# A change to a kernel

A Trainium2 kernel in Tile. Each change is traced through the code before it is run; then its result is given, and at the end why.

## The inputs

From the reference program:

~~~python
D_MODEL = 1024
BATCH = 1
SEQ = 1024
DEPTH = 1
GRID_W = 64
CTX_LEN = 256
N_HEADS = 8
HEAD_DIM = 64
ATTN_W = N_HEADS * HEAD_DIM
WIN_ROWS_MAX = 8
WIN_COLS = 16
FOURIER_GROUPS = 4
FOURIER_GROUP_DIM = 64
FOURIER_W = FOURIER_GROUPS * FOURIER_GROUP_DIM
CONV_W = 256
CONV_K = 31
N_BRANCHES = 3
NORM_EPS = 1e-6
IN_SIZES = (ATTN_W,) * 4 + (FOURIER_W,) * 2 + (CONV_W,) * 3 + (D_MODEL,) * N_BRANCHES
IN_W = sum(IN_SIZES)
kernel_name = 'hybrid_natten_fourier_conformer_prefix_block'
_drawn_inputs = setup_inputs
def setup_inputs(seed: int = 0) -> dict:
    key = jax.random.key(seed)
    ks = jax.random.split(key, 20)
    def nrm(k, shape, s):
        return jax.random.normal(k, shape, jnp.float32) * s
    return {
        'x': nrm(ks[0], (BATCH, SEQ, D_MODEL), 1.0),
        'c': nrm(ks[1], (BATCH, D_MODEL), 1.0),
        'ctx': nrm(ks[2], (BATCH, CTX_LEN, D_MODEL), 1.0),
        'c_ctx': nrm(ks[3], (D_MODEL,), 1.0),
        'w_mod': nrm(ks[4], (DEPTH, D_MODEL, 3 * D_MODEL), 0.5 * D_MODEL ** -0.5),
        'b_mod': nrm(ks[5], (DEPTH, 3 * D_MODEL), 0.01),
        'g_pre': 1.0 + nrm(ks[6], (DEPTH, D_MODEL), 0.02),
        'g_post': 1.0 + nrm(ks[7], (DEPTH, D_MODEL), 0.02),
        'w_in': nrm(ks[8], (DEPTH, D_MODEL, IN_W), D_MODEL ** -0.5),
        'rpb': nrm(ks[9], (DEPTH, N_HEADS, 2 * WIN_ROWS_MAX - 1, 2 * WIN_COLS - 1), 0.5),
        'w_four': nrm(ks[10], (DEPTH, FOURIER_W, FOURIER_W), FOURIER_W ** -0.5),
        'conv_dw': nrm(ks[11], (DEPTH, CONV_K, CONV_W), CONV_K ** -0.5),
        'conv_db': nrm(ks[12], (DEPTH, CONV_W), 0.01),
        'conv_ln_g': 1.0 + nrm(ks[13], (DEPTH, CONV_W), 0.02),
        'conv_ln_b': nrm(ks[14], (DEPTH, CONV_W), 0.01),
        'w_pw': nrm(ks[15], (DEPTH, CONV_W, CONV_W), CONV_W ** -0.5),
        'p_attn': nrm(ks[16], (DEPTH, ATTN_W, D_MODEL), ATTN_W ** -0.5),
        'p_four': nrm(ks[17], (DEPTH, FOURIER_W, D_MODEL), FOURIER_W ** -0.5),
        'p_conv': nrm(ks[18], (DEPTH, CONV_W, D_MODEL), CONV_W ** -0.5),
        'w_out': nrm(ks[19], (DEPTH, D_MODEL, D_MODEL), D_MODEL ** -0.5),
    }
def setup_inputs(seed=0):
    import zlib
    import numpy as np
    out = dict(_drawn_inputs(seed))
    spreads = {}
    factors = {'b_mod': 5.172,
     'g_pre': 6.523,
     'g_post': 25.982,
     'rpb': 5.323,
     'conv_db': 50.985,
     'conv_ln_g': 39.654,
     'conv_ln_b': 64.0}
    for name, (base, spread) in spreads.items():
        noise = np.random.default_rng([zlib.crc32(name.encode()), seed]).standard_normal(out[name].shape)
        drawn = base * np.exp(spread * noise) if base else spread * noise
        out[name] = jnp.asarray(drawn.astype(out[name].dtype))
    for name, factor in factors.items():
        out[name] = (out[name] * factor).astype(out[name].dtype)
    return out
~~~

## The kernel

This version passes the check below. Parts that the changes do not touch are left out, as marked.

~~~python
import math
from contextlib import ExitStack
import numpy as np
import concourse.bass as bass
import concourse.tile as tile
from concourse import mybir
from concourse._compat import with_exitstack
from concourse.masks import make_identity
F32 = mybir.dt.float32
F32R = mybir.dt.float32r
BF16 = mybir.dt.bfloat16
AF = mybir.ActivationFunctionType
ALU = mybir.AluOpType
PSUM = bass.MemoryType.PSUM
DRAM = bass.MemoryType.DRAM
P = 128
D = 1024
T = 1024
TC = 256
KT = D // P
EPS = 1e-6
OFF = 1.0e30
BIG = 3.0e38
GW = 64
ROWS = T // GW
CONV_K = 31
PADL = CONV_K // 2
RPB_R0 = 5
RPB_ROWS = 26
RPB_PITCH = 32
# ... lines 31 to 33 left out
COL_BSH, COL_BSC, COL_GPRE, COL_C, COL_DB, COL_LG, COL_LB, COL_DW = 0, 8, 16, 24, 40, 42, 44, 46
NCOL = COL_DW + 2 * CONV_K
def dap(ap, offset, dims):
    return bass.AP(tensor=ap.tensor, offset=ap.offset + offset, ap=dims)
def f32(ap):
    return ap.bitcast(F32)
@with_exitstack
def block_kernel(ctx: ExitStack, tc: tile.TileContext, x, ctxt, wmodp, wgate,
# ... lines 42 to 44 left out
    def after(later, earlier):
        tc.add_manual_dep(later.ins, earlier.ins.name,
                          mybir.DependencyInfo(mybir.DependencyClass.NoSync, mybir.DependencyReason.DATA),
                          reason="issue order")
    def pools(stack, **kw):
        return stack.enter_context(tc.tile_pool(reuse_waits="tile", **kw))
    dpool = ctx.enter_context(tc.tile_pool(name="dpool", bufs=1, space=DRAM))
    vd = dpool.tile([T + TC, D], F32, name="vd")
    fcd = dpool.tile([8, P, T], F32, name="fcd")
    thd = dpool.tile([16, P, T], F32, name="thd")
    wsd = dpool.tile([8, P, 1024], F32, name="wsd")
    cst = ctx.enter_context(tc.tile_pool(name="cst", bufs=1))
    wp = ctx.enter_context(tc.tile_pool(name="wp", bufs=2))
    hstack = ctx.enter_context(ExitStack())
    hp = pools(hstack, name="hp", bufs=1)
    colt = cst.tile([P, NCOL], F32, name="colt")
    sp.dma_start(colt, cols)
    ident = cst.tile([P, P], F32, name="ident")
    make_identity(nc, ident)
    mhalf = cst.tile([P, 1], F32, name="mhalf")
    pool.memset(mhalf, -0.5)
    ones = cst.tile([P, P], F32, name="ones")
    pool.memset(ones, 1.0)
    hb = cst.tile([P, 4], F32, name="hb")
    dve.tensor_scalar(out=hb, in0=colt[:, COL_LG:COL_LG + 4], scalar1=0.5, scalar2=None, op0=ALU.mult)
    hh = [hp.tile([P, T], F32R, tag=f"hh{k}", name=f"hh{k}") for k in range(KT)]
    hl = [hp.tile([P, T], F32R, tag=f"hl{k}", name=f"hl{k}") for k in range(KT)]
    def split(src, hi, lo, lo_eng=None):
        return act.copy(hi, src), (lo_eng or pool).tensor_tensor(out=lo, in0=src, in1=f32(hi), op=ALU.subtract)
    wq = []
    held = []
    state = {"raw": 0, "spl": 0, "grain": 2}
    def wreq(ap, k, n, parts=1, lo=None):
        wq.append([ap, k, n, None, None, None, parts, lo])
        return len(wq) - 1
    def emit_raw(i):
        while state["raw"] <= min(i, len(wq) - 1):
            e = wq[state["raw"]]
            t = wp.tile([P, e[1], e[2]], F32, tag="raw", bufs=2, name=f"raw{state['raw']}")
            sp.dma_start(t, e[0])
            e[3] = t
            state["raw"] += 1
    def emit_split(i):
        while state["spl"] <= min(i, len(wq) - 1):
# ... lines 89 to 94 left out
            e[4] = wp.tile([P, e[1], e[2]], F32R, tag="whi", name=f"whi{j}")
            e[5] = wp.tile([P, e[1], e[2]], F32R, tag="wlo", name=f"wlo{j}")
# ... lines 97 to 103 left out
    def wget(i):
        emit_split(i)
        emit_raw(i + 1)
        emit_split(i + 1)
        emit_raw(i + 2)
        return wq[i][4], wq[i][5]
    def wcol(c0, parts=1):
        return wreq(w_in[:, c0:c0 + P].rearrange("(k p) c -> p k c", p=P), KT, P, parts)
    def mm3(ps, wh, wl, mh, ml, start, stop, **kw):
        pe.matmul(ps, wh, mh, start=start, stop=False, **kw)
        pe.matmul(ps, wh, ml, start=False, stop=False, **kw)
        pe.matmul(ps, wl, mh, start=False, stop=stop, **kw)
    def tokens_half(pm, wh, wl, half):
        ps = pm.tile([P, 512], F32, tag="m", name="ps")
        s = slice(half * 512, half * 512 + 512)
        for k in range(KT):
            mm3(ps, wh[:, k], wl[:, k], hh[k][:, s], hl[k][:, s], k == 0, k == KT - 1)
            if (k + 1) % state["grain"] == 0 and k < KT - 1:
                yield None
        yield ps
    def run(gen):
        ps = None
        for v in gen:
            if v is not None:
                ps = v
        return ps
    def wv(ch, kk):
        return wreq(w_in[kk * 512:(kk + 1) * 512, V0 + ch * 256:V0 + ch * 256 + 256]
                    .rearrange("(k p) c -> p k c", p=P), 4, 256, 2, [pool,dve])
    def wdft(m, ch):
        return wreq(m[:, ch * 256:(ch + 1) * 256].rearrange("(k p) c -> p k c", p=P), 4, 256, 2, None)
# ... lines 135 to 152 left out
    i_p = [0] * 8
    plan = [["s0", "q1"], ["k2", "q2"], ["k3", "q3"], ["g2", "g3"]]
    for what in sum(plan, []) + ["s1"]:
        n = int(what[1])
# ... lines 157 to 181 left out
    H = (slice(0, 512), slice(512, 1024))
    def wide(tag, name):
        return wp.tile([P, KT, P], F32, tag=tag, name=name).rearrange("p k c -> p (k c)")
    sct = p0.tile([P, KT, 32], F32, name="sct")
    pool.memset(sct, 0.0)
    cth2 = p0.tile([P, 2 * KT], F32, name="cth2")
# ... lines 188 to 192 left out
    sel = p0.tile([P, 2], F32, name="sel")
# ... lines 194 to 200 left out
    mods = [cst.tile([P, 2, KT], F32, name=f"mods{v}") for v in range(2)]
    sv, av, svc, avc = mods[0][:, 0], mods[0][:, 1], mods[1][:, 0], mods[1][:, 1]
    def mod_load(a):
        for kk in range(KT // 2):
            t = wts[a, kk] = pz.tile([P, D], F32, tag="wmod", name="wt", bufs=8)
            sp.dma_start(t, wmodp[(a * KT // 2 + kk) * P:(a * KT // 2 + kk + 1) * P, :])
    def mod_rows(a):
        mps[a] = (ps0.tile([P, 512], F32, tag="c2_1", name="mps", bufs=1) if a < 2 else
                  pst0.tile([P, 512], F32, tag="tp", name="mps"))
        for k in range(KT):
            j = 32 * (k % 4)
            pe.matmul(mps[a][j:j + 32], sct[:, k], wts[a, k // 2][:, k % 2 * 512:k % 2 * 512 + 512],
                      start=k < 4, stop=k >= 4)
        r = mrow[a] = p0.tile([P, 512], F32, tag="mrow", name="mrow", bufs=1)
        act.copy(r, mps[a])
    def mod_cols(a):
        r = mrow[a]
        ps = pst0.tile([P, 4, 2], F32, tag="tp", name="mc")
        for q in range(4):
            pe.matmul(ps[:, q], r[:, q * P:(q + 1) * P], sel, start=True, stop=True)
        ks = slice(2 * a, 2 * a + 2)
        for v in range(2):
            dve.tensor_tensor(out=mods[v][:, :, ks], in0=ps.rearrange("p (s q) v -> p s q v", s=2)[:, :, :, v],
                              in1=colt[:, 0:2 * KT].rearrange("p (s k) -> p s k", s=2)[:, :, ks], op=ALU.add)
            dve.tensor_tensor(out=mods[v][:, 1, ks], in0=mods[v][:, 1, ks],
                              in1=colt[:, COL_GPRE + 2 * a:COL_GPRE + 2 * a + 2], op=ALU.mult)
    def norm_load(src, i, pl):
        xt = pl.tile([P, D], F32, tag=f"x{i}", name=f"x{i}")
        sp.dma_start(xt, src[i * P:(i + 1) * P, :])
        return xt
    def norm_scale(xt, pl, jp, jtag, eng=None):
        jk = jp.tile([P, D], F32, tag=jtag, name="sq", bufs=1)
        ms = pl.tile([P, 1], F32, tag="ms", name="ms", bufs=3)
# ... lines 234 to 236 left out
        else:
            ss = pl.tile([P, 1], F32, tag="ss", name="ss", bufs=3)
            act.activation(jk, xt, AF.Square, accum_out=ss)
            dve.tensor_scalar(out=ms, in0=ss, scalar1=1.0 / D, scalar2=EPS, op0=ALU.mult, op1=ALU.add)
        rs = pl.tile([P, 1], F32, tag="rs", name="rs", bufs=3)
# ... lines 242 to 246 left out
    def w0_load(k):
        w0[k] = [pz.tile([P, 384], F32, tag="w0r", name="wr", bufs=4)]
        sp.dma_start(w0[k][0], w_in[k * P:(k + 1) * P, CA0:CA0 + 384])
    def w0_split(k, lo=None):
        w0[k] += [pz.tile([P, 384], F32R, tag=f"w0{x}", name=f"w0{x}", bufs=4) for x in "hl"]
        split(*w0[k], lo)
    xT = {}
    def turn_bank(k, h):
        tag = {2: "c0_1", 3: "c1_1", 4: "c0_0", 5: "c1_0", 6: "c0_1", 7: "c1_1"}.get(k) if h == 0 else None
        return (ps0.tile([P, 512], F32, tag=tag, name="tp", bufs=1) if tag else
                pst0.tile([P, 512], F32, tag="tp", name="tp"))
    def turn_out(k, tp, eng):
        xT[k, 0] = p0.tile([P, 512], F32, name=f"xT{k}")
        if eng is act:
            act.copy(xT[k, 0], tp)
        else:
            dve.tensor_copy(xT[k, 0], tp)
    def turn(k, h, eng=None):
        tp = turn_bank(k, h)
        for i in range(4):
            pe.transpose(tp[:, i * P:(i + 1) * P], xts[h * 4 + i][:, k * P:(k + 1) * P], ident)
        if h == 0:
            turn_out(k, tp, eng)
        else:
            xT[k, h] = tp
            h_part(k, h)
    def h_part(k, h):
        src, t = xT[k, h], pz.tile([P, 512], F32, tag="h32", name="h32", bufs=3)
        act.activation(hh[k][:, H[h]], src, AF.Identity, scale=av[:, k:k + 1], bias=sv[:, k:k + 1])
        dve.tensor_scalar(out=t, in0=src, scalar1=av[:, k:k + 1], scalar2=sv[:, k:k + 1], op0=ALU.mult, op1=ALU.add)
        dve.tensor_tensor(out=hl[k][:, H[h]], in0=t, in1=f32(hh[k][:, H[h]]), op=ALU.subtract)
    def c_part(k, h):
        _, wh, wl = w0[k]
        if k == 0:
            for c in range(3):
                c_ps[c][h] = ps0.tile([P, 512], F32, tag=f"c{c}_{h}", name=f"c{c}_{h}", bufs=1)
# ... lines 283 to 290 left out
    def scales(i, eng=None):
        return norm_scale(xts[i], p0, p0 if eng is None else pz, "sq" if eng is None else "junk", eng)
# ... lines 293 to 388 left out
    UE, UW = 529, 1060
    u = [cv.tile([P, UW], F32, name=f"u{c}") for c in range(2)]
    cacc = [cva.tile([P, T + 2], F32, name=f"cacc{c}") for c in range(2)]
# ... lines 392 to 395 left out
    def glu(c, h, ca, cb):
        th = gt.tile([P, 512], F32, tag="gth", name="th")
        act.activation(th, cb, AF.Tanh, scale=0.5)
        dst = u[c].rearrange("p (r x) -> p r x", r=2)[:, :, 7 + 256 * h:263 + 256 * h]
        th, ca = (v.rearrange("p (x r) -> p r x", r=2) for v in (th, ca))
        dve.scalar_tensor_tensor(out=dst, in0=th, scalar=1.0, in1=ca, op0=ALU.add, op1=ALU.mult)
    dwt = colt[:, COL_DW:COL_DW + 2 * CONV_K]
    dve.tensor_scalar(out=dwt, in0=dwt, scalar1=0.5, scalar2=None, op0=ALU.mult)
    def wk(c, k):
        return dwt[:, c * CONV_K + k:c * CONV_K + k + 1]
    wsum2 = cv.tile([P, 2, 16], F32, name="wsum2")
# ... lines 407 to 410 left out
    cb_ = cv.tile([P, 512], F32, name="cb_")
    def fir(acc, src, ws, n, first=None):
        for k, w in enumerate(ws):
            v = src[:, k:k + n]
            if k > 0:
                tc.keep_in_program_order(dve.scalar_tensor_tensor(
                    out=acc, in0=v, scalar=w, in1=acc, op0=ALU.mult, op1=ALU.add))
            elif first is None:
                after(dve.tensor_scalar(out=acc, in0=v, scalar1=w, scalar2=None, op0=ALU.mult), ctx_scaled[-1])
            else:
                dve.scalar_tensor_tensor(out=acc, in0=v, scalar=w, in1=first, op0=ALU.mult, op1=ALU.subtract)
            yield
# ... lines 423 to 426 left out
        yield from fir(pa, ue, [wk(c, k) for k in range(0, CONV_K, 2)], 513)
        yield from fir(cb_, uo, [wk(c, k) for k in range(1, CONV_K, 2)], 512)
# ... lines 429 to 437 left out
    ca1 = [cv.tile([P, 512], F32, name=f"ca1{h}") for h in range(2)]
# ... lines 439 to 441 left out
    def conv_all():
        for c in range(2):
            yield from conv_gen(c)
    conv = conv_all()
    def taps(n):
        for _ in range(n):
            next(conv, None)
# ... lines 449 to 452 left out
    kctx = [kcp.tile([P, 2, TC], F32R, name=f"kctx{p}") for p in range(4)]
    bx = ExitStack()
    hcp = pools(bx, name="hcp", bufs=1)
    ch_ = [hcp.tile([P, TC], F32R, name=f"ch{k}") for k in range(KT)]
    cl_ = [hcp.tile([P, TC], F32R, name=f"cl{k}") for k in range(KT)]
    yf = [hcp.tile([P, T], F32, name=f"yf{m}") for m in range(2)]
    fa = pools(bx, name="fa", bufs=1)
    uts = [fa.tile([P, T], F32, tag=f"fold{c}", name=f"ut{c}") for c in range(2)]
# ... lines 461 to 465 left out
    def defer(n, f):
        if now[0] is None:
            f()
        else:
            later.append((now[0] + n, f))
    def put_k(dst, ps, s):
        for h_, (a, b) in enumerate(((0, 64), (64, 0))):
            act.activation(dst[a:a + 64, h_, s], ps[a:a + 64], AF.Copy, scale=-0.125)
            def low(h_=h_, a=a, b=b):
                dve.scalar_tensor_tensor(out=dst[b:b + 64, h_, s], in0=ps[a:a + 64], scalar=-0.125,
                                         in1=f32(dst[a:a + 64, h_, s]), op0=ALU.mult, op1=ALU.subtract)
            defer(1 + h_, low)
    def gate_tile(wi, pmx, tmp, pre, post):
        wh, wl = wget(wi)
        for h in range(2):
# ... lines 481 to 483 left out
            th = tmp.tile([P, 512], F32, tag="gth", name="th")
            act.activation(th, ps, AF.Tanh, scale=0.5)
            s = slice(h * 512, h * 512 + 512)
            def gate(th=th, ps=ps, s=s):
                dve.scalar_tensor_tensor(out=th, in0=th, scalar=1.0, in1=ps, op0=ALU.add, op1=ALU.mult)
                pool.tensor_tensor(out=post(s), in0=pre(s), in1=th, op=ALU.mult)
            defer(1, gate)
            yield
    def col_tile(wi, use):
        wh, wl = wget(wi)
        for h in range(2):
            for v in tokens_half(pm, wh, wl, h):
                if v is not None:
                    use(h, v)
                yield
    vcount = []
    def vtag():
        vcount.append(0)
        i = len(vcount) % 4
        return {"tag": "vs", "bufs": 2} if i < 2 else {"tag": ("e32", "o32")[i - 2], "bufs": 1}
    def value_part(ch, wi, tiles):
        wh, wl = wget(i_v[ch][wi])
        for t in range(10):
# ... lines 507 to 515 left out
            if wi == 1 and t % 2 == 1:
                for i in range(2):
                    vs = hb2["p"].tile([P, 2, 4, 64], F32R, **vtag(), name="vs")
# ... lines 519 to 523 left out
    def context_keys(p):
        wh, wl = wget(i_kc[p])
        ps = pm.tile([P, 256], F32, tag="m", name="ps")
        for k in range(KT):
            mm3(ps, wh[:, k], wl[:, k], ch_[k], cl_[k], k == 0, k == KT - 1)
            if k == 3:
                yield
        put_k(kctx[p], ps, slice(0, TC))
        yield
    def dft_part(ch, i, eo):
        wh, wl = wget(i_dft[ch][i])
        eo.append(pm.tile([P, 2, 256], F32, tag="m", name="eo"))
# ... lines 536 to 542 left out
        for m in range(2):
            pse, pso = eo[0][:, m], eo[1][:, m]
            es = b2.tile([P, 256], F32, tag="es", name="es")
# ... lines 546 to 554 left out
    def put_th(row):
        def use(h, v):
            th = gt.tile([P, 512], F32, tag="gth", name="th")
            act.activation(th, v, AF.Tanh, scale=0.5)
            sp.dma_start(thd[row][:, h * 512:h * 512 + 512], th)
        return use
    hb2 = {}
    def main_b():
# ... lines 563 to 565 left out
        for what in border:
            n = int(what[1])
            if what[0] == "v":
                if what[2] == "0":
                    tiles = [pm.tile([P, 2, 256], F32, tag="m", name="ps") for _ in range(5)]
# ... lines 571 to 583 left out
    def adv(n):
        for _ in range(n):
            next(main, None)
            tap["acc"] += tap["rate"]
            while tap["acc"] >= 1.0:
                tap["acc"] -= 1.0
                taps(1)
# ... lines 591 to 596 left out
    for k in range(KT):
        adv(1)
        tp = pt_.tile([P, 256], F32, tag="t", name="tp")
        for i in range(2):
            pe.transpose(tp[:, i * P:(i + 1) * P], cts[i][:, k * P:(k + 1) * P], ident)
        h32 = cz.tile([P, 256], F32, tag="h32", name="h32")
# ... lines 603 to 609 left out
    def half_load(src, shape, tag, bp, b2, rtag=None):
        r = b2.tile(shape, F32, tag=rtag or f"cr{tag}", name=f"r_{tag}", bufs=2 if rtag else 1)
        sp.dma_start(r, src)
        hi = bp.tile(shape, F32R, name=f"h_{tag}")
        lo = bp.tile(shape, F32R, name=f"l_{tag}")
        split(r, hi, lo)
        return hi, lo
# ... lines 617 to 619 left out
    ef, of, alt = [], [], []
    def fold(c):
        ut = uts[c]
        e32 = b2.tile([P, 512], F32, tag="e32", name="e32", bufs=1)
        o32 = b2.tile([P, 512], F32, tag="o32", name="o32", bufs=1)
# ... lines 625 to 629 left out
        eh, el = bp.tile([P, 512], F32R, name=f"eh{c}"), bp.tile([P, 512], F32R, name=f"el{c}")
        oh, ol = bp.tile([P, 512], F32R, name=f"oh{c}"), bp.tile([P, 512], F32R, name=f"ol{c}")
# ... lines 632 to 635 left out
    def fold_alt(c):
        ut = uts[c]
        df = b2.tile([P, 512], F32, tag="e32", name="df", bufs=1)
        a32 = b2.tile([P, 2], F32, tag="a32", name="a32")
        pool.tensor_copy(a32[:, 0:1], ut[:, 512:513])
        dve.tensor_tensor(out=df, in0=ut[:, 0:T:2], in1=ut[:, 1:T:2], op=ALU.subtract)
        dve.tensor_reduce(out=a32[:, 1:2], in_=df, axis=mybir.AxisListType.X, op=ALU.add)
        ah, al = bp.tile([P, 2], F32R, name=f"ah{c}"), bp.tile([P, 2], F32R, name=f"al{c}")
        split(a32, ah, al)
        alt.append((ah, al))
# ... lines 646 to 650 left out
    for si, (bh_, bl_) in enumerate(((bch, bcl), (bsh, bsl))):
        for k in range(2):
            ps = pt_.tile([P, 256], F32, tag="t", name="ps")
            mm3(ps, bh_, bl_, wfh[:, k], wfl[:, k], True, True)
            hi = fa.tile([P, 256], F32R, name=f"wch{si}{k}")
            lo = fa.tile([P, 256], F32R, name=f"wcl{si}{k}")
# ... lines 657 to 660 left out
    for si, (f, nm) in enumerate(((ef, "a"), (of, "b"))):
        fh = fa.tile([P, 4, 256], F32R, tag="fold0" if si else "foldbh", name=f"{nm}h")
        fl = fa.tile([P, 4, 256], F32R, tag="fold1" if si else "foldbl", name=f"{nm}l")
        for n in range(4):
            ps = pt_.tile([P, 256], F32, tag="t", name="ps")
# ... lines 666 to 674 left out
    for m in range(2):
        ps = pt_.tile([P, 2], F32, tag="t", name="ps")
# ... lines 677 to 679 left out
        ed = bp.tile([P, 3], F32, name=f"ed{m}")
# ... lines 681 to 699 left out
    WJ = (24, 32, 32, 24)
    CJ = (0, 8, 24, 40)
    MJ = (0, 1, 1, 2)
    mk = a1.tile([P, 6, 384], BF16, name="mk")
    pool.dma_start(mk, masks)
    raws = {}
    def bias_base(p, a, h_, ty):
        t = a1.tile([P, 12, 32], F32, tag=f"braw{h_}{ty}", name="braw")
        off = (2 * p + h_) * RPB_ROWS * RPB_PITCH + (RPB_R0 - 4 * a) * RPB_PITCH - 8 * ty
        sp.dma_start(t.rearrange("p a b -> p (a b)"),
                     dap(rpbp, off, [[RPB_PITCH, 8], [1, 16], [1, 384]]))
        raws[h_, ty] = t
# ... lines 712 to 715 left out
    def k_tile(p):
        kst = a1.tile([P, 2, T], F32R, tag="kst", name="kst", bufs=2)
        wh, wl = wget(i_k[p])
        for h in range(2):
            for v in tokens_half(pm, wh, wl, h):
                if v is not None:
                    put_k(kst, v, slice(h * 512, h * 512 + 512))
                yield
        kv[p] = [kst, [], None]
    def q_tile(p):
        wh, wl = wget(i_q[p])
        for h in range(2):
            qd = a1.tile([P, 2, 2, 4, P], F32R, tag="qd", name="qd", bufs=3)
# ... lines 729 to 733 left out
                def dst(q0, hl_, h_, qd=qd):
                    return qd[q0:q0 + 64, hl_, h_, :, ::-1].rearrange("p j (r c) -> p j r c", r=8)
                def high(h_, src=src, dst=dst):
                    act.copy(dst(64 * h_, 0, h_), src[h_])
                def low(h_, src=src, dst=dst, qd=qd):
                    a, b = 64 * h_, 64 - 64 * h_
                    dve.tensor_tensor(out=dst(a, 1, h_), in0=src[h_], in1=f32(dst(a, 0, h_)), op=ALU.subtract)
                    sp.dma_start(f32(qd[b:b + 64, :, h_]), f32(qd[a:a + 64, :, h_]))
# ... lines 742 to 747 left out
        vc = a1.tile([P, 2, 256], F32R, tag="vc", name="vc", bufs=2)
# ... lines 749 to 753 left out
    def main_l():
        yield from k_tile(0)
        yield from q_tile(0)
        yield from k_tile(1)
# ... lines 758 to 763 left out
    omat = bp.tile([P, P], F32R, name="omat")
    act.activation(omat, ones, AF.Copy, scale=1.0 / 256.0)
    yc = [bp.tile([P, T], F32, name=f"yc{m}") for m in range(2)]
    vs8 = bp.tile([P, 8], F32, name="vs8")
    halves = [slice(h * 514, h * 514 + 512) for h in range(2)]
    def split_ln(src):
        hi = b2.tile([P, 512], F32R, tag="lnh", name="hi", bufs=4)
        lo = b2.tile([P, 512], F32R, tag="lnl", name="lo", bufs=4)
        split(src, hi, lo, dve)
        return hi, lo
    def pair_sum(v0, v1):
        t = b2.tile([P, 512], F32, tag="lnt", name="t")
        dve.tensor_tensor(out=t, in0=v0, in1=v1, op=ALU.add)
        return split_ln(t)
    cs = [pair_sum(cacc[0][:, s], cacc[1][:, s]) for s in halves]
    sqs = []
    for h, s in enumerate(halves):
        adv((1, 1)[h])
        mean = psw.tile([P, 512], F32, tag="sw", name="mean")
# ... lines 783 to 785 left out
        for c in range(2):
            dve.tensor_tensor(out=cacc[c][:, s], in0=cacc[c][:, s], in1=mean, op=ALU.subtract)
            tq.append(b2.tile([P, 512], F32, tag="lnq", name="t"))
            act.activation(tq[c], cacc[c][:, s], AF.Square)
        sqs.append(pair_sum(*tq))
    rs8 = bp.tile([P, 8], F32, name="rs8")
    dgs = []
    for h in range(2):
        adv((2, 2)[h])
        pv_ = psc.tile([P, 4, 2], F32, tag="sc", name="pv_")
# ... lines 796 to 802 left out
        dg = b2.tile([P, 4, P], F32, tag="lnt", name="dg")
# ... lines 804 to 807 left out
    for h in range(2):
        adv((2, 1)[h])
        rsb.append(psw.tile([P, 512], F32, tag="sw", name="rsb"))
        pe.matmul(rsb[h], ones, dgs[h], start=True, stop=True)
    zz = []
    for h, s in enumerate(halves):
        zz.append([])
        for c in range(2):
            z = cacc[c][:, s]
            dve.tensor_tensor(out=z, in0=z, in1=rsb[h], op=ALU.mult)
            th = b2.tile([P, 512], F32, tag="lnt", name="th")
# ... lines 819 to 823 left out
    for h, s in enumerate(halves):
        adv((4, 2)[h])
        for m in range(2):
            ms = slice(m * P, (m + 1) * P)
            ps = psw.tile([P, 512], F32, tag="sw", name="ps")
# ... lines 829 to 838 left out
    scf = psc.tile([P, 3, 512], F32, name="scb").rearrange("p a b -> p (a b)")
    ao_stack = ExitStack()
    aop = pools(ao_stack, name="aop", bufs=1, side="right")
    attn = [aop.tile([P, T], F32, tag="attn", name="attn0", bufs=2)]
    ag = pools(ats, name="ag", bufs=2)
    a2 = pools(ats, name="a2", bufs=2)
    def s_tile(d):
        wh, wl = wget(i_s[d][2])
        for h in range(2):
            for v in tokens_half(pm, wh, wl, h):
                if v is not None:
                    th = ag.tile([P, 512], F32, tag="gth", name="th")
                    act.activation(th, v, AF.Tanh, scale=0.5)
                    sp.dma_start(thd[d][:, h * 512:h * 512 + 512], th)
                yield
    th3 = []
    def ga_tile(p):
        if p == 3:
            wh, wl = wget(i_ga[p])
            for h in range(2):
# ... lines 859 to 861 left out
                th = a2.tile([P, 512], F32, tag="th3", name="th3")
# ... lines 863 to 870 left out
    FILL = {"k": k_tile, "q": q_tile, "s": s_tile, "g": ga_tile}
    live = {}
    biases = [a2.tile([P, 640], F32, name=f"bias{h_}", bufs=1) for h_ in range(2)]
# ... lines 874 to 876 left out
    FULL = (lambda n: slice(384 - n, 640), lambda n: slice(0, TC + n))
    WIN = (lambda n: 0, lambda n: TC)
    CTX = (lambda n: n, lambda n: 0)
    def bias_add(p, a, j, h_):
        W = WJ[j]
        n = 12 * W
        dst = biases[h_][:, WB0[h_](n)].rearrange("p (r w) -> p r w", w=W)
        pool.tensor_tensor(out=dst, in0=mk[:, a * 3 + MJ[j], 0:n].rearrange("p (r w) -> p r w", w=W),
                           in1=raws[h_, min(j, 1)][:, :, 0:W], op=ALU.subtract)
        if j % 3 == 0 and (p, a) != (3, 1):
            bias_base(p + a, 1 - a, h_, j // 3)
    def scores(p, a, j, h_):
        kst, qds, vc = kv[p]
        W, C = WJ[j], CJ[j]
        n = 12 * W
        r0 = 4 * a
        if h_ == 0:
            vt = a2.tile([P, 3, 256], F32R, tag="vt", name="vt", bufs=3)
# ... lines 895 to 908 left out
    def exps(p, a, j, h_):
        n = 12 * WJ[j]
        pr = a2.tile([P, n + TC], F32, tag="pr", name="pr", bufs=3)
        mn = a2.tile([P, 1], F32, tag="mn", name="mn", bufs=3)
        sc = scf[:, 512 - n:512 + TC] if h_ == 0 else scf[:, 512 + TC:1024 + n]
        dve.tensor_tensor_reduce(out=pr, in0=sc, in1=biases[h_][:, FULL[h_](n)], scale=1.0, scalar=BIG,
                                 op0=ALU.add, op1=ALU.min, accum_out=mn)
        live["pr", p, a, j, h_] = pr, mn
    def expo(p, a, j, h_):
        pr, mn = live["pr", p, a, j, h_]
        sums = a2.tile([P, 1], F32, tag="sums", name="sums", bufs=3)
        act.activation(pr, pr, AF.Exp, scale=-1.0, bias=mn, accum_out=sums)
        live["pr", p, a, j, h_] = pr, sums
    def norm(p, a, j, h_):
        pr, sums = live["pr", p, a, j, h_]
        rc = a2.tile([P, 1], F32, tag="rc", name="rc", bufs=3)
        dve.reciprocal(rc, sums)
        dve.tensor_scalar(out=pr, in0=pr, scalar1=rc, scalar2=None, op0=ALU.mult)
    def bands(j):
        return ((P, 0, 5),) if WJ[j] == 32 else ((4 * WJ[j], 0, 3), (P, 3, 5))
    def turn(p, a, j, h_):
        n, kw = 12 * WJ[j], 4 * WJ[j]
        pr, _ = live.pop(("pr", p, a, j, h_))
        tp = ppt.tile([P, 8, P], F32, tag="tp", name="tp")
        for b in range(5):
            w0, c0 = WIN[h_](n), CTX[h_](n)
            src = pr[:, w0 + b * kw:w0 + (b + 1) * kw] if b < 3 else pr[:, c0 + (b - 3) * P:c0 + (b - 2) * P]
            pe.transpose(tp[0:(kw if b < 3 else P), b], src, ident)
        live["tp", p, a, j, h_] = tp
    def turn_hi(p, a, j, h_):
        tp = live.pop(("tp", p, a, j, h_))
        pt = a2.tile([P, 5, 2, P], F32R, tag="pt", name="pt")
        for q, b0, b1 in bands(j):
            act.copy(pt[0:q, b0:b1, 0], tp[0:q, b0:b1])
        live["pt", p, a, j, h_] = pt, tp
    def turn_lo(p, a, j, h_):
        pt, tp = live["pt", p, a, j, h_]
        for q, b0, b1 in bands(j):
            dve.tensor_tensor(out=pt[0:q, b0:b1, 1], in0=tp[0:q, b0:b1], in1=f32(pt[0:q, b0:b1, 0]),
                              op=ALU.subtract)
    def weighted(p, a, j, h_):
        vc = kv[p][2]
        kw = 4 * WJ[j]
        vt, (pt, _) = live["vt", p, a, j], live.pop(("pt", p, a, j, h_))
        if h_ == 0:
            live["pv"] = ppv.tile([P, 2, 2, P], F32, tag="pv", name="pv")
        o = live["pv"][:, h_].rearrange("p a b -> p (a b)")
        for b in range(5):
            vv = vt[0:kw, b, h_ * P:(h_ + 1) * P] if b < 3 else vc[:, b - 3, h_ * P:(h_ + 1) * P]
            mv = pt[0:(kw if b < 3 else P), b].rearrange("p a b -> p (a b)")
            pe.matmul(o, vv, mv, start=(b == 0), stop=(b == 4))
        live["o", p, a, j, h_] = o
    def swap(p, a, j, h_):
        if h_ == 0:
            live["t"] = (a2.tile([P, 256], F32, tag="pvs", name="s_"), a2.tile([P, 256], F32, tag="pvt", name="t_"))
        lo_, hi_ = ((64, 0), (0, 64))[h_]
        act.copy(live["t"][0][hi_:hi_ + 64], live["o", p, a, j, h_][lo_:lo_ + 64])
    def join(p, a, j, h_):
        s_, t_ = live["t"]
        o = live.pop(("o", p, a, j, h_))
        hi_ = (0, 64)[h_]
        dve.tensor_tensor(out=t_[hi_:hi_ + 64], in0=o[hi_:hi_ + 64], in1=s_[hi_:hi_ + 64], op=ALU.add)
        if h_ == 0:
            return
        dst = attn[p].rearrange("p (r c) -> p r c", c=GW)[:, 8 * a:8 * a + 8, 16 * j:16 * j + 16]
        pool.tensor_tensor(out=dst, in0=t_[:, 0:P][:, ::-1].rearrange("p (r c) -> p r c", c=16),
                           in1=t_[:, P:2 * P][:, ::-1].rearrange("p (r c) -> p r c", c=16), op=ALU.add)
# ... lines 976 to 978 left out
    def fill_pair(p):
        for what in plan[p]:
            yield from FILL[what[0]](int(what[1]))
    units = [(p, a, j, h_) for p in range(4) for a in range(2) for j in range(4) for h_ in range(2)]
    NU = len(units)
# ... lines 984 to 987 left out
    for i in range(NU + 4):
        n = i % 16
        if n == 0:
            for _ in cur:
                pass
            if i < NU:
                cur, left = fill_pair(i // 16), 16 * len(plan[i // 16])
                if i > 0:
                    attn.append(aop.tile([P, T], F32, tag="attn", name=f"attn{i // 16}", bufs=2))
# ... lines 997 to 1001 left out
        def at(lag, f):
            if 0 <= i - lag < NU:
                f(*units[i - lag])
# ... lines 1005 to 1034 left out
    mgt = [mp.tile([P, 4, T], F32, name=f"mg{i}") for i in range(2)]
# ... lines 1036 to 1040 left out
    d2 = pools(d2s, name="d2", bufs=5)
    def tmp(name):
        return d2.tile([P, 512], F32, tag="tmp", name=name)
    def slot(i, name):
        return gp.tile([P, T], F32R, tag=f"g{i}", name=name)
# ... lines 1046 to 1052 left out
    MG = (6, 5, 4, 7, 3, 2, 1, 0)
    ts = {}
    def parts(k):
        return [[f32(v) for v in bop[i][k]] for i in ((1, 1), 1, (2, 1), (2, 2))]
    def h_sums(k):
        (b11, l11), (b12, l12), _, (b22, l22) = parts(k)
        for n in (1, 2, 3, 0):
            i = 4 * k + (n - 1) % 4
            ts[n, k] = mg[MG[i // 2]][:, H[i % 2]]
        t0, t1, t2, t3 = (ts[n, k] for n in range(4))
        dve.tensor_tensor(out=t0, in0=b12, in1=l12, op=ALU.add)
        dve.tensor_tensor(out=t2, in0=b22, in1=l22, op=ALU.add)
        dve.tensor_tensor(out=t1, in0=t0, in1=b11, op=ALU.subtract)
        dve.tensor_tensor(out=t1, in0=t1, in1=l11, op=ALU.subtract)
        dve.tensor_tensor(out=t3, in0=t2, in1=t0, op=ALU.subtract)
        dve.tensor_tensor(out=t2, in0=t2, in1=t1, op=ALU.subtract)
    def h_last(k):
        b21, l21 = parts(k)[2]
        t2 = ts[4, k] = ts[2, k]
        dve.tensor_tensor(out=t2, in0=b21, in1=t2, op=ALU.subtract)
        dve.tensor_tensor(out=t2, in0=t2, in1=l21, op=ALU.add)
    def h_split(n, *ks):
        for k in ks:
            split(ts[n, k], *bop[n][k], dve)
    ops = {}
    NP = len(pairs)
    def wtile(nm):
        return [wp.tile([P, KT, P], F32R, tag=t, name=nm) for t in ("whi", "wlo")]
    def put(n, name, src, hl_, j):
        dst = [v[:, 4 * j:4 * j + 4] for v in hl_]
        split(src, *dst, dve)
        ops[n, name] = dst
    def blocks(n):
        if n >= NP:
            c0, c1 = ((n - NP + 4 * i) * P for i in range(2))
            return (mgt[0][:, :, c0:c0 + P], mgt[1][:, :, c0:c0 + P],
                    mgt[0][:, :, c1:c1 + P], mgt[1][:, :, c1:c1 + P])
        r0, r1 = (wq[i][3] for i in pairs[n][2])
        return r0[:, 0:4], r0[:, 4:8], r1[:, 0:4], r1[:, 4:8]
    def prep_a(n):
        if n < NP:
            emit_raw(pairs[n][2][1])
        a11, a12, _, _ = blocks(n)
        c0 = wtile(f"c0{n}")
        put(n, "a11", a11, c0, 0)
        put(n, "a12", a12, c0, 1)
    def wsum(n, i):
        a11, a12, a21, a22 = blocks(n)
        i0, i1, op = ((a21, a22, ALU.add), (ops.get((n, 0)), a11, ALU.subtract), (a11, a21, ALU.subtract),
                      (a12, ops.get((n, 1)), ALU.subtract))[i]
        t = swp.tile([P, 512], F32, tag="sw", name=f"w{i}")
        t = t.rearrange("p (k c) -> p k c", k=4)
        dve.tensor_tensor(out=t, in0=i0, in1=i1, op=op)
        ops[n, i] = t
    def prep_b(n, which=(0, 1)):
        if (n, "c1") not in ops:
            ops[n, "c1"] = [slot(12 + i, f"c1{n}").rearrange("p (k c) -> p k c", k=8) for i in range(2)]
        for i in which:
            put(n, f"s{i + 1}", ops[n, i], ops[n, "c1"], i)
    def prep_c(n, which=(0, 1)):
        if (n, "c2") not in ops:
            ops[n, "c2"] = wtile(f"c2{n}")
        for i in which:
            put(n, f"s{3 + i}", ops[n, 2 + i], ops[n, "c2"], i)
    def prep_d(n):
        c3 = (slot(15 if n == 1 else 14, f"c3{n}") if n < NP else hp.tile([P, T], F32R, tag="hh7", name=f"c3{n}"))
        c3 = c3.rearrange("p (k c) -> p k c", k=8)
        c3 = c3[:, 0:4], c3[:, 4:8]
        put(n, "a22", blocks(n)[3], c3, 0)
    def raws(n):
        emit_raw(pairs[n - 1][2][1] + 2)
    def product(ps, n, a, b, start):
        ah, al = ops[n, a]
        for k in range(4):
            mm3(ps, ah[:, k], al[:, k], *(bop if n < NP else wop)[b][k], start and k == 0, k == 3, skip_group_check=True)
    def bank(name):
        return pm.tile([P, 512], F32, tag="m", name=name)
    def snap(n, ps, eng, name):
        t = tmp(name) if n < NP else d3.tile([P, 512], F32, name=name, **(dict(tag="tmp", bufs=2) if name == "s5" else dict(tag="c")))
        if eng is act:
            act.copy(t, ps)
        else:
            dve.tensor_copy(t, ps)
        return t
    def emit_th(row, h, src):
        th = d2.tile([P, 512], F32, tag="th", name="th", bufs=2)
        act.activation(th, src, AF.Tanh, scale=0.5)
        sp.dma_start(row[:, H[h]], th)
    def emit_gate(n, i, h, src):
        if n >= NP:
            pend.append((n, i, h, src))
            return
        kind, d, _ = pairs[n]
        s = H[h]
        if kind == "a":
            act.activation(mg[d + i][:, s], src, AF.Tanh, scale=0.5)
        elif kind == "s":
            emit_th(thd[d + i], h, src)
        else:
            th = d2.tile([P, 512], F32, tag="th", name="th", bufs=2)
            act.activation(th, src, AF.Tanh, scale=0.5)
            dve.scalar_tensor_tensor(out=th, in0=th, scalar=1.0, in1=src, op0=ALU.add, op1=ALU.mult)
            pool.tensor_tensor(out=mg[d + i][:, s], in0=mg[d + i][:, s], in1=th, op=ALU.mult)
            sp.dma_start(fcd[d + i][:, s], mg[d + i][:, s])
    def add(eng, a, b):
        eng.tensor_tensor(out=a, in0=a, in1=b, op=ALU.add)
        return a
    px = {}
    pend = []
    def step(n, what):
        if what == "p1":
            px[n, "x"] = bank("x")
            product(px[n, "x"], n, "a11", (1, 1), True)
            px[n, "s1"] = snap(n, px[n, "x"], act, "s1")
        elif what == "p2":
            px[n, "y"] = bank("y")
            product(px[n, "y"], n, "a12", (2, 1), True)
        elif what == "g2":
            emit_gate(n, 0, 0, add(dve, px[n, "s1"], px[n, "y"]))
        elif what == "p5":
            px[n, "z"] = bank("z")
            product(px[n, "z"], n, "s1", 1, True)
            if n > 0:
                px[n, "s5"] = snap(n, px[n, "z"], act, "s5")
        elif what == "p6":
            product(px[n, "x"], n, "s2", 2, False)
            px[n, "s2"] = snap(n, px[n, "x"], dve, "u2")
        elif what == "p7":
            product(px[n, "x"], n, "s3", 3, False)
            px[n, "u3"] = snap(n, px[n, "x"], dve, "u3")
        elif what == "g7":
            if n == 0:
                px[n, "s5"] = snap(n, px[n, "z"], act, "s5")
            emit_gate(n, 1, 1, add(dve, *(px[n, v] for v in (("s5", "u3") if n < NP else ("u3", "s5")))))
        elif what == "p3":
            if n == 0:
                px[n, "v"] = bank("v")
                product(px[n, "v"], n, "s4", (2, 2), True)
            else:
                product(px[n, "z"], n, "s4", (2, 2), False)
        elif what == "g3":
            t = add(dve, px[n, "s2"], px[n, "z"])
            if n == 0:
                t = add(dve, t, px[n, "v"])
            emit_gate(n, 0, 1, t)
        elif what == "p4":
            if n < NP:
                px[n, "w"] = bank("w")
                product(px[n, "w"], n, "a22", 4, True)
            else:
                product(px[n, "x"], n, "a22", 4, False)
                emit_gate(n, 1, 0, px[n, "x"])
        elif what == "g4":
            emit_gate(n, 1, 0, add(dve, px[n, "u3"], px[n, "w"]))
    allman = ExitStack()
    allman.enter_context(tc.manual_schedule(engines={
        mybir.EngineType.PE, mybir.EngineType.Activation, mybir.EngineType.DVE, mybir.EngineType.Pool,
        mybir.EngineType.SP}))
    def reg(i, h):
        emit_th(thd[12 + i], h, run(tokens_half(pm, *wf[i], h)))
    state["lo"] = dve
    emit_split(i_f[0])
    h_sums(0)
    h_sums(1)
    wf = [wget(w) for w in i_f]
    del state["lo"]
    reg(0, 1)
    h_sums(2)
    reg(0, 0)
    prep_a(0)
    h_sums(3)
    reg(1, 1)
    for i in (0, 1, 3, 2):
        wsum(0, i)
    h_split(2, 0, 1)
    reg(1, 0)
    prep_c(0, (1,))
    prep_d(0)
    raws(1)
    order = [8, 9, 10, 11, 14, 15, 0, 1, 2, 3, 12, 13, 4, 5, 6, 7]
    gh, gl = [], []
    def stack_load():
        for k in range(8):
            for t, s in zip((hh, hl), H):
                sp.dma_start(f32(t[k][:, H[0]]), fcd[k][:, s])
    def stack_in(*ks):
        for k in ks:
            gh.append(slot(order[2 * k], f"gh{k}"))
            gl.append(slot(order[2 * k + 1], f"gl{k}"))
        for t, s in zip((hh, hl), H):
            for k in ks:
                split(f32(t[k][:, H[0]]), gh[k][:, s], gl[k][:, s], dve)
    def go(n, *what):
        for w in what:
            step(n, w)
    go(0, "p1", "p2")
    h_split(2, 2, 3)
    prep_b(0, (1,))
    go(0, "p3")
    prep_a(1)
    h_split(1, 0, 1, 2, 3)
    prep_b(0, (0,))
    prep_c(0, (0,))
    go(1, "p1", "p2")
    go(0, "g2")
    h_split(3, 0, 1)
    go(0, "p6")
    h_split(3, 2, 3)
    wsum(1, 0)
    wsum(1, 1)
    go(0, "p5")
    prep_b(1, (1, 0))
    go(0, "p7")
    wsum(1, 2)
    wsum(1, 3)
    prep_d(1)
    raws(2)
    go(1, "p6", "g2")
    prep_c(1)
    prep_a(2)
    h_last(0)
    go(1, "p5")
    wsum(2, 0)
    wsum(2, 1)
    h_last(1)
    go(0, "g3")
    go(1, "p7")
    prep_b(2, (1, 0))
    go(0, "g7")
    go(1, "p3")
    h_split(4, 0, 1)
    go(2, "p1", "p2")
    go(1, "g3")
    h_last(2)
    h_last(3)
    go(1, "g7")
    h_split(4, 2, 3)
    for r in (6, 7, 4, 5, 0, 1):
        sp.dma_start(mg[r], fcd[r])
    go(2, "p6", "g2")
    wsum(2, 2)
    wsum(2, 3)
    go(2, "p5")
    prep_c(2)
    go(0, "p4")
    prep_d(2)
    raws(3)
    go(0, "g4")
    go(1, "p4", "g4")
    go(2, "p7")
    prep_a(3)
    go(2, "p4", "g7", "g4")
    for i in range(4):
        wsum(3, i)
    prep_d(3)
    prep_b(3)
    raws(4)
    go(2, "p3", "g3")
    prep_c(3)
    for n in range(3, NP):
        more = n + 1 < NP
        go(n, "p1", "p2", "g2")
        if more:
            prep_a(n + 1)
            wsum(n + 1, 0)
            wsum(n + 1, 1)
        else:
            stack_load()
        go(n, "p4")
        if more:
            prep_d(n + 1)
        else:
            stack_in(0, 1, 2)
        go(n, "p6")
        if more:
            wsum(n + 1, 2)
            wsum(n + 1, 3)
            raws(n + 2)
        else:
            stack_in(3)
            state["lo"] = dve
            emit_split(i_p[0])
        go(n, "p5")
        if more:
            prep_b(n + 1)
        else:
            stack_in(4)
        go(n, "p7", "g7", "g4")
        if not more:
            stack_in(5)
        go(n, "p3", "g3")
        if more:
            prep_c(n + 1)
    stack_in(6, 7)
    hslot = [f"h{c}{k}" for k in range(KT) for c in "hl"]
    def hw(i, name):
        return hp.tile([P, T], F32, tag=hslot[i], name=name)
    wr = {}
    def load_blocks(j):
        for b in range(4):
            wr[b, j] = hw(2 * b + j, f"wr{b}{j}")
            r0 = (b // 2) * 512 + j * 256
            sp.dma_start(wr[b, j].rearrange("p (k c) -> p k c", k=2),
                         w_out[r0:r0 + 256, (b % 2) * 512:(b % 2) * 512 + 512].rearrange("(k p) c -> p k c", p=P))
    def wt(n, j, eng):
        i0, i1 = ((1, 0), (3, 4), (3, 1), (2, 5))[n]
        wr[4 + n, j] = wr[1, j] if n == 2 else hw((8, 10, None, 6)[n] + j, f"wt{n}{j}")
        eng.tensor_tensor(out=wr[4 + n, j], in0=wr[i0, j], in1=wr[i1, j], op=ALU.subtract)
    def wstore(n):
        for j in range(2):
            sp.dma_start(wsd[2 * n + j], wr[4 + n, j])
    WB = (0, 2, 4, 5, 6, 3, 7)
    WK = ((1, 1), (2, 1), 1, 2, 3, (2, 2), 4)
    WD = ((2, 3), (6, 7), (0, 1), (10, 11), (4, 5), (12, 13), (8, 9),
          (4, 5), (6, 7), (0, 1), (2, 3), (8, 9), (10, 11), (14, 15))
    WL = {8: 8, 9: 9, 10: 10, 11: 11, 12: 14}
    wop = {k: [None] * 4 for k in WK}
    wld = {}
    def wload(i):
        b, j = WB[i // 2], i % 2
        r0 = (b // 2) * 512 + j * 256
        t = wld[i] = (gp.tile([P, T], F32, tag=f"g{WL[i]}", name=f"wl{i}") if i in WL else
                      wp.tile([P, T], F32, tag="raw", name=f"wl{i}", bufs=2))
        sp.dma_start(t.rearrange("p (k c) -> p k c", k=2),
                     w_out[r0:r0 + 256, (b % 2) * 512:(b % 2) * 512 + 512].rearrange("(k p) c -> p k c", p=P)
                     if b < 4 else wsd[2 * (b - 4) + j].rearrange("p (k c) -> p k c", k=2))
    def wsplit(i, lo=None):
        b, j = WB[i // 2], i % 2
        v = [hp.tile([P, T], F32R, tag=hslot[t], name=f"wo{i}") if i < 7 else slot(t, f"wo{i}") for t in WD[i]]
        split(wld[i] if i in wld else wr[b, j], *v, lo or dve)
        for k in range(2):
            wop[WK[i // 2]][2 * j + k] = tuple(t[:, H[k]] for t in v)
    csil = cst.tile([P, KT], F32, name="csil")
    cth = cst.tile([P, KT], F32, name="cth")
    gacc = hw(14, "gacc")
    gate = {}
    gws, grow = {}, []
    def gw_load(k):
        if k < 8:
            t = gws[k] = hw((12, 13, 15)[k % 3], "gw")
            sp.dma_start(t, wgate[k * P:(k + 1) * P, :])
    def gate_rows(k):
        if k == 0:
            act.activation(cth, colt[:, COL_C:COL_C + KT], AF.Tanh, scale=0.5)
            dve.scalar_tensor_tensor(out=csil, in0=cth, scalar=1.0, in1=colt[:, COL_C:COL_C + KT],
                                     op0=ALU.add, op1=ALU.mult)
            dve.tensor_scalar(out=gacc, in0=gws[0], scalar1=csil[:, 0:1], scalar2=None, op0=ALU.mult)
        else:
            dve.scalar_tensor_tensor(out=gacc, in0=gws[k], scalar=csil[:, k:k + 1], in1=gacc,
                                     op0=ALU.mult, op1=ALU.add)
            if k > 0:
                gw_load(k + 2)
    def grow_load():
        for i in range(2):
            grow.append(hw(12 + i, "grow"))
            sp.dma_start(grow[i], dap(rows2, i * D, [[0, P], [1, D]]))
    def gate_end():
        ggb = gate["ggb"] = hw(15, "ggb")
        for s in H:
            ps = bank("ps")
            pe.matmul(ps, ones, gacc[:, s], start=True, stop=True)
            dve.scalar_tensor_tensor(out=ggb[:, s], in0=ps, scalar=0.5, in1=grow[0][:, s], op0=ALU.mult, op1=ALU.add)
            pool.tensor_tensor(out=ggb[:, s], in0=ggb[:, s], in1=grow[1][:, s], op=ALU.mult)
    thq = {}
    def th_load(d):
        for h in range(2):
            for b in (1, 2):
                t = thq[d, b, h] = tmp("th") if b == 1 else swp.tile([P, 512], F32, tag="sw", name="th")
                sp.dma_start(t, thd[d + 8 * (b == 1)][:, H[h]])
# ... lines 1422 to 1436 left out
    def side(d, h):
# ... lines 1438 to 1466 left out
        if (d, h) == (7, 0):
            wload(7)
            c0 = wtile("c0o")
            put(NP, "a11", mgt[0][:, :, 0:P], c0, 0)
            put(NP, "a12", mgt[1][:, :, 0:P], c0, 1)
            wsum(NP, 2)
        for i in WS.get((d, h), ()):
            wsplit(i)
    WS = {(4, 0): (0,), (4, 1): (1,), (5, 0): (2,), (5, 1): (3,), (6, 0): (4,), (6, 1): (5,), (7, 0): (6,)}
# ... lines 1476 to 1482 left out
    ssum = cst.tile([P, 16], F32, name="ssum")
    yrow, vrow = {}, {}
    def flush():
        while pend:
            emit_out(*pend.pop(0))
    xts = {}
    def x_load(n):
        for i in range(2):
            t = xts[n, i] = wp.tile([P, D], F32, tag="raw", name="xt", bufs=2)
            r = (n - NP + 4 * i) * P
            sp.dma_start(t, x[r:r + P, :])
    def emit_out(n, i, h, src):
        t = n - NP + 4 * i
        ggb = gate["ggb"]
        first = (t, 1 - h) not in yrow
        ss = ssum[:, 2 * t + h:2 * t + h + 1]
        sq = d3.tile([P, 512], F32, tag="tmp", name="sq", bufs=2)
        act.activation(sq, src, AF.Square, accum_out=ss)
        if first:
            v = vrow[t] = d3.tile([P, 1], F32, tag="v", name="v", bufs=4)
# ... lines 1503 to 1507 left out
        if (i, h) == (1, 0):
            y = yrow[t, h] = d3.tile([P, 512], F32, tag="c", name="y")
            dve.tensor_tensor(out=y, in0=src, in1=ggb[:, H[h]], op=ALU.mult)
        elif (n, i, h) == (NP + 3, 0, 1):
            y = yrow[t, h] = swp.tile([P, 512], F32, tag="sw", name="y")
# ... lines 1513 to 1520 left out
        rs = d3.tile([P, 1], F32, tag="rs", name="rs", bufs=2)
        pool.tensor_tensor(out=rs, in0=v, in1=mhalf, op=ALU.pow)
        xt = xts[n, i]
        for s, y in ((H[v], yrow[t, v]) for v in (1 - h, h)):
            dve.scalar_tensor_tensor(out=xt[:, s], in0=y, scalar=rs, in1=xt[:, s], op0=ALU.mult, op1=ALU.add)
            sp.dma_start(out[t * P:(t + 1) * P, s], xt[:, s])
    n = NP
    wsum(n, 0)
    go(n, "p1")
    prep_b(n, (0,))
    wsum(n, 1)
    wsplit(7)
    prep_b(n, (1,))
    go(n, "p2", "g2")
    wsplit(8)
    go(n, "p5")
# ... lines 1537 to 1550 left out
    prep_a(n + 1)
    go(n, "p3", "g3")
    wsum(n + 1, 2)
    prep_b(n + 1)
    wsum(n + 1, 3)
    flush()
    go(n, "g7")
    go(n, "p4")
    prep_c(n + 1)
    go(n + 1, "p1")
    prep_d(n + 1)
    for n in range(NP + 1, NP + 4):
        more = n + 1 < NP + 4
        go(n, "p2", "p6", "g2")
        flush()
        x_load(n)
        if more:
            prep_a(n + 1)
            wsum(n + 1, 0)
# ... lines 1570 to 1572 left out
        flush()
        if more:
            prep_b(n + 1)
            wsum(n + 1, 2)
            wsum(n + 1, 3)
        go(n, "g7")
        if more:
            go(n, "p3", "g3")
            prep_c(n + 1)
        else:
            flush()
            go(n, "p3", "g3")
        flush()
        go(n, "p4")
        if more:
            prep_d(n + 1)
            go(n + 1, "p1")
        else:
            flush()
# ... lines 1592 to 1595 left out
def _masks():
    m = np.full((P, 6, 384), OFF, np.float32)
    for a in range(2):
        for jt, (j, W, C) in enumerate(((0, 24, 0), (1, 32, 8), (3, 24, 40))):
            v = m[:, a * 3 + jt, :12 * W].reshape(8, 16, 12, W)
            for r in range(8):
                rs = min(max(8 * a + r - 4, 0), ROWS - 8) - 4 * a
                for c in range(16):
                    cs = min(max(16 * j + c - 8, 0), GW - 16) - C
                    v[7 - r, 15 - c, rs:rs + 8, cs:cs + 16] = 0.0
    return m
def _constants():
    n = np.arange(512)
    ph = 2.0 * np.pi * ((n[:, None] * n[None, :]) % 1024) / 1024.0
    d = np.arange(64)
    pd = 2.0 * np.pi * ((d[:, None] * d[None, :]) % 64) / 64.0
    bc, bs = np.zeros((P, P)), np.zeros((P, P))
    for i in range(2):
        s = slice(64 * i, 64 * i + 64)
        bc[s, s], bs[s, s] = np.cos(pd) / 256.0, np.sin(pd) / 256.0
    return [a.astype(np.float32) for a in (bc, bs, np.cos(ph), np.sin(ph))]
def kernel(**inputs):
# ... lines 1618 to 1620 left out
    def col(v, n):
        return v.reshape(n, P).T
# ... lines 1623 to 1641 left out
    for name, a in arrays.items():
        a = np.ascontiguousarray(a)
        feed[f"in_{name}_dram"] = a
        aps.append(nc.dram_tensor(f"in_{name}_dram", a.shape, mybir.dt.from_np(a.dtype), kind="ExternalInput").ap())
    o = nc.dram_tensor("out_0_dram", (T, D), F32, kind="ExternalOutput").ap()
# ... lines 1647 to 1651 left out
~~~

## The check

Each version is built for the chip and then run in the instruction-level simulator with its race detector on. The run must end, and the outputs must be finite and agree with the reference within bounds. A version can fail by a data race, a semaphore race, a deadlock, NaN or inf, wrong values, a read of memory that it has not written, or a refusal by the build. The simulator fills memory that was never written with NaN and refuses most reads of bytes that still belong to an earlier tile. Tile gives a tile its slot at its first write; tiles of one tag take their slots in the order in which the code first writes them, while other ready work may be reordered; a deadlock over slots is found when the kernel is built.

## Change 1, to the kernel above

~~~diff
--- before.py
+++ after.py
@@ -1176,7 +1176,7 @@
                 px[n, "s5"] = snap(n, px[n, "z"], act, "s5")
         elif what == "p6":
             product(px[n, "x"], n, "s2", 2, False)
-            px[n, "s2"] = snap(n, px[n, "x"], dve, "u2")
+            px[n, "s2"] = snap(n, px[n, "x"], dve if n < NP else act, "u2")
         elif what == "p7":
             product(px[n, "x"], n, "s3", 3, False)
             px[n, "u3"] = snap(n, px[n, "x"], dve, "u3")
@@ -1256,6 +1256,7 @@
     go(1, "p1", "p2")
     go(0, "g2")
     h_split(3, 0, 1)
+    h_last(0)
     go(0, "p6")
     h_split(3, 2, 3)
     wsum(1, 0)
@@ -1268,25 +1269,24 @@
     prep_d(1)
     raws(2)
     go(1, "p6", "g2")
+    h_last(1)
     prep_c(1)
     prep_a(2)
-    h_last(0)
     go(1, "p5")
     wsum(2, 0)
     wsum(2, 1)
-    h_last(1)
     go(0, "g3")
+    h_last(2)
     go(1, "p7")
     prep_b(2, (1, 0))
+    go(1, "p3")
+    go(2, "p1", "p2")
+    h_split(4, 0, 1)
     go(0, "g7")
-    go(1, "p3")
-    h_split(4, 0, 1)
-    go(2, "p1", "p2")
+    h_last(3)
     go(1, "g3")
-    h_last(2)
-    h_last(3)
+    h_split(4, 2, 3)
     go(1, "g7")
-    h_split(4, 2, 3)
     for r in (6, 7, 4, 5, 0, 1):
         sp.dma_start(mg[r], fcd[r])
     go(2, "p6", "g2")
@@ -1307,11 +1307,13 @@
     prep_d(3)
     prep_b(3)
     raws(4)
-    go(2, "p3", "g3")
+    go(2, "p3")
+    go(3, "p1")
+    go(2, "g3")
     prep_c(3)
     for n in range(3, NP):
         more = n + 1 < NP
-        go(n, "p1", "p2", "g2")
+        go(n, "p2", "g2")
         if more:
             prep_a(n + 1)
             wsum(n + 1, 0)
@@ -1340,7 +1342,10 @@
         go(n, "p7", "g7", "g4")
         if not more:
             stack_in(5)
-        go(n, "p3", "g3")
+        go(n, "p3")
+        if more:
+            go(n + 1, "p1")
+        go(n, "g3")
         if more:
             prep_c(n + 1)
     stack_in(6, 7)
~~~

### Trace

1. The diff, in order.
 - `step` "p6": for n >= NP the "u2" snap moves from `dve` to `act`. It reads PSUM bank x and writes a `d3` tile, tag "c".
 - `h_last(0)` moves before `go(0, "p6")`. `h_last(1)` moves before `prep_c(1)`, and `h_last(2)` moves after `go(0, "g3")`. These touch halves of `mg` through `ts`, on DVE.
 - `go(1, "p3")`, `go(2, "p1", "p2")` and `h_split(4, 0, 1)` now precede `go(0, "g7")`. The `go` calls among them touch `pm` tag "m" and `d2` tag "tmp".
 - `h_last(3)` comes after g7 of 0, and `h_split(4, 2, 3)` comes before `go(1, "g7")`.
 - `go(3, "p1")` goes between p3 and g3 of 2. Inside the loop, p1 of n+1 goes between p3 and g3 of n, and "p1" leaves the loop head.

2. The "p6" snap. `act.copy(t, ps)` reads fp32 PSUM and writes fp32 SBUF, both of which ScalarE may do. The value is the same copy. In the output phase, `px[n, "s2"]` is next read in "g3" by a DVE add, a dependency that Tile tracks. The following `product(px[n, "x"], ..., "s3", ...)` on PE writes bank x after the snap's read, which is also tracked. The tile order within tag "c" is unchanged. The operand is legal.

3. Do the earlier `h_last` calls change a value? `h_last(k)` rewrites `ts[2, k]` as b21 - t2 + l21. The old t2 must first have been split by `h_split(2, k)`. Those run at `h_split(2, 0, 1)` before `prep_c(0, (1,))` and at `h_split(2, 2, 3)` after `go(0, "p1", "p2")`, both before every new position. `h_split(3, ...)` reads `ts[3, k]`, a different half: i = 4k+2 against i = 4k+1. The readers `h_split(4, 0, 1)` and `h_split(4, 2, 3)` follow h_last(0), (1) and h_last(2), (3) respectively. The (2, 1) inputs are only read. Values hold.

4. Are operands ready for the moved products? `go(2, "p1", "p2")` reads `ops[2, "a11"]` and "a12", put by `prep_a(2)`, which stands before `go(1, "p5")`. `go(1, "p3")` reads "s4", put by `prep_c(1)`, which is earlier. `go(3, "p1")` follows `prep_a(3)`. In the loop, `prep_a(n + 1)` stands near the head of trip n. The `more` guard stops p1 at n = NP, which the later `go(n, "p1")` issues itself. Each n gets p1 exactly once.

5. Engine order in this region. `tc.manual_schedule(engines={PE, Activation, DVE, Pool, SP})` is entered before all of it, so each engine keeps the order of the code. So here an ACT instruction that waits for a slot holds back every later ACT instruction. Slots therefore have to be counted.

6. Slots of tag "tmp". `d2 = pools(d2s, name="d2", bufs=5)` and `tmp` passes no `bufs`, so there are five. For n < NP every `snap` takes one: s1 in p1, u2 in p6, u3 in p7. s5 is taken in p5 if n > 0, but for n = 0 it is taken in g7: `if n == 0: px[n, "s5"] = snap(n, px[n, "z"], act, "s5")`. Last uses are s1 at g2, u2 at g3, s5 at g7 and u3 at g4. Each `emit_gate` ends with an ACT Tanh reading the tile.

7. The new order by hand, writing live sets after each event.
 - p1(0): s1(0). p1(1): s1(0), s1(1). g2(0): s1(1).
 - p6(0): + u2(0), 2 live. p7(0): + u3(0), 3 live.
 - p6(1): + u2(1), 4 live. g2(1): frees s1(1), 3 live.
 - p5(1): + s5(1), leaving u2(0), u3(0), u2(1), s5(1), 4 live.
 - g3(0): frees u2(0), 3 live.
 - p7(1): + u3(1), leaving u3(0), u2(1), s5(1), u3(1), 4 live.
 - p3(1): none. p1(2): + s1(2), 5 live, all slots taken. p2(2): none.
 - g7(0): s5(0) needs a sixth.

8. Can any of the five be freed before s5(0) is written?
 - u3(0) is read by `add(dve, px[n, "u3"], px[n, "w"])` in g4(0), far later.
 - u2(1) is freed in g3(1), s5(1) in g7(1), u3(1) in g4(1) and s1(2) in g2(2).
 - The earliest is g3(1), whose release includes `act.activation(..., src, AF.Tanh...)` on the u2(1) tile. That instruction stands behind the s5(0) `act.copy` on the same in-order ACT stream.
 So the s5(0) copy waits for a slot whose release needs a later ACT instruction. This is a cycle.

9. The same count for the former order is a test of the method. There g7(0) came right after p7(1): u3(0), u2(1), s5(1), u3(1), s5(0) make 5. Its Tanh freed s5(0) before s1(2), which made 5 again. The old order fits exactly, so the count agrees with the pool size and the move is what adds the sixth.

10. Do unseen lines alter this? `pairs` is not printed, but every kind in `emit_gate` reads `src` with an ACT Tanh. NP exceeds 3, since `raws(4)` reads `pairs[3]`. No printed line gives "tmp" another size.

11. PSUM at the same point: z(0), z(1), x(2), y(2) make four, below the five of x(0), y(0), v(0), x(1), y(1) at `go(1, "p1", "p2")`. The steady loop at p1(n+1) holds z(n) and x(n+1) in PSUM, and u2(n) and s1(n+1) in "tmp". Those places hold.

12. Weighing. The moved h_last calls, the ACT snap and the loop rotation raise no fault. The displacement of g7(0) behind p1(2) asks for six live tiles from five slots, with the only releases behind the waiting ACT copy. The forecast is a slot deadlock, found while the kernel is built, before any value is computed.

Verdict before the run: it deadlocks (chance of passing: 4 in 100).

### Result

The version deadlocked.

~~~text
DeadlockException: Deadlock detected!
Tile s5_6149 (needed by I-6150, InstTensorCopy from kernel.py::1133) is waiting for a slot of tag 'tmp' of pool 'd2' (bufs=5); all of that tag's slots are held by s1_6130, s5_6072, u2_6039, u3_6014, u3_6097.
If the tiles on a line above must be live at the same time, raise bufs= for their tag or give some of them another tag.
  line 1652, in kernel: with tile.TileContext(nc) as tc:
~~~

## Trying a fix

Steps 7 and 8 found this fault. The waiting `s5_6149` is s5(0) at `go(0, "g7")`; `u3_6014`, `u2_6039`, `s5_6072`, `u3_6097` and `s1_6130` are u3(0), u2(1), s5(1), u3(1) and s1(2), the five holders. The repair must put g7 of 0 ahead of p1 of 2.

~~~diff
--- before.py
+++ after.py
@@ -1281,7 +1281,7 @@
     prep_b(2, (1, 0))
     go(1, "p3")
+    go(0, "g7")
     go(2, "p1", "p2")
     h_split(4, 0, 1)
-    go(0, "g7")
     h_last(3)
     go(1, "g3")
~~~

After p7 of 1 four "tmp" tiles live; s5(0) is the fifth, and its gate ends its use before s1(2) takes that slot. The peak stays at five, and p3 of 1 takes none. Bank z of 0 is also released before x of 2 is written. The rotated loop needs fewer tiles. The remaining risks are the left-out size of tag "c", where the u2 copy now waits on ScalarE, and the unseen `pairs`; neither is likely to fail. Chance of passing: 88 in 100.

The patched version passed the check.

The run confirms that s5(0), requested while four tiles live, and then s1(2) fit the five slots; it does not single out the other kept hunks, and the patched version was not run on a chip. The patch cures the fault for the check. It gives up placing `go(2, "p1", "p2")` and `h_split(4, 0, 1)` ahead of `go(0, "g7")`. The cause's "must" is false: `go(1, "g3")` ahead of `go(0, "g7")` would free u2(1) as well.

## Why change 1 failed

The rule comes from the code: `d2` has `bufs=5`, `tmp` adds no `bufs`, and `tc.manual_schedule` keeps each engine in code order, so a release that stands behind a waiting instruction on its own engine cannot come. Before the change, `go(0, "g7")` stood ahead of `go(2, "p1", "p2")`, so s5 of product 0 was released before s1 of product 2 needed a slot.

On a chip. The build stops while the instructions are being ordered, so no program exists and nothing reaches a chip.

The trace in hindsight. One sentence of step 6 is false: not every `emit_gate` ends with the ACT Tanh, since for n < NP the `else` branch goes on to read `src` in a DVE `scalar_tensor_tensor`. The cycle stands, because every kind still needs the Tanh before the tile is released. Steps 7 and 8 decided it, and their counts hold. The former order in step 9 also recounts to five, both at s5 of product 0 and then at s1 of product 2. Step 10's sentence on the size of "tmp" holds of pool `d2` only: printed lines give pool `d3` a tag "tmp" of its own with `bufs=2`, which takes no slot of `d2`. Step 10 reasoned without `pairs`, which is not printed; the message settles `bufs=5` and the sixth request. The patched version, which keeps the moved `h_last` calls, the ACT "u2" snap and the rotated "p1", bears out steps 2, 3, 4 and 11 in the simulator so far as they concern these lines.

To carry over. When steps are reordered under a manual schedule, recount the live tiles of each shared tag at every new allocation. Include an allocation hidden in a later step, such as the s5 snap that product 0 makes only in "g7", and where all slots are taken, check that the uses of at least one held tile can all finish without waiting for the new allocation or for anything queued behind it on its engine.
